# A change to a kernel

A Trainium2 kernel in raw Bass. Each change is traced through the code before it is run; then its result is given, and at the end why.

## The inputs

From the reference program:

~~~python
D_MODEL = 1024
BATCH = 1
SEQ = 1024
DEPTH = 1
DEC_BATCH = 8
DEC_SEQ = 1
PAST_LEN = 4096
PAGE_SIZE = 128
D_CONV = 512
CONV_W = 3
N_HEADS = 8
Q_LORA = 384
KV_LORA = 256
NOPE_DIM = 64
ROPE_DIM = 32
V_DIM = 64
QK_DIM = NOPE_DIM + ROPE_DIM
ROPE_BASE = 10000.0
ATTN_SCALE = QK_DIM ** -0.5
Q_BLOCK = 128
N_GROUPS = 4
EXP_PER_GROUP = 8
N_EXPERTS = N_GROUPS * EXP_PER_GROUP
TOP_K = 2
D_EXPERT = 512
MOE_BLOCK = 128
DN_ALPHA = (2 * DEPTH) ** 0.25
DN_BETA = (8 * DEPTH) ** -0.25
LN_EPS = 1e-5
RMS_EPS = 1e-6
_IN_SPLITS = (D_CONV, 2 * D_CONV, 3 * D_CONV, 3 * D_CONV + Q_LORA,
              3 * D_CONV + Q_LORA + KV_LORA, 3 * D_CONV + Q_LORA + KV_LORA + ROPE_DIM,
              3 * D_CONV + Q_LORA + KV_LORA + ROPE_DIM + D_MODEL)
IN_COLS = 3 * D_CONV + Q_LORA + KV_LORA + ROPE_DIM + 2 * D_MODEL
kernel_name = 'hybrid_conv_mla_hmoe_step'
~~~

The reference program's inputs, by name, type and shape:

~~~text
x_prompt: float32 [1, 1024, 1024]
x_sample: float32 [8, 1, 1024]
cache_ckv: float32 [1, 320, 128, 256]
cache_krope: float32 [1, 320, 128, 32]
state_conv: float32 [1, 8, 2, 512]
page_table: int32 [8, 32]
w_in: float32 [1, 1024, 4256]
conv_w: float32 [1, 3, 512]
q_norm_g: float32 [1, 384]
w_uq: float32 [1, 384, 768]
kv_norm_g: float32 [1, 256]
w_uk: float32 [1, 256, 8, 64]
w_uv: float32 [1, 256, 8, 64]
w_br_conv: float32 [1, 512, 1024]
w_br_attn: float32 [1, 512, 1024]
w_o: float32 [1, 1024, 1024]
ln1_g: float32 [1, 1024]
ln1_b: float32 [1, 1024]
router_w_group: float32 [1, 1024, 4]
router_b_group: float32 [1, 4]
router_w_expert: float32 [1, 1024, 32]
router_b_expert: float32 [1, 32]
w_gate: float32 [1, 32, 1024, 512]
w_up: float32 [1, 32, 1024, 512]
w_down: float32 [1, 32, 512, 1024]
ln2_g: float32 [1, 1024]
ln2_b: float32 [1, 1024]
~~~

## The kernel

This version passes the check below. Parts that the changes do not touch are left out, as marked.

~~~python
from contextlib import ExitStack
import numpy as np
import concourse.bass as bass
from concourse import mybir
F32 = mybir.dt.float32
I32 = mybir.dt.int32
U32 = mybir.dt.uint32
ALU = mybir.AluOpType
ACT = mybir.ActivationFunctionType
AX_X = mybir.AxisListType.X
ds = bass.ds
P = 128
D = 1024
SEQ = 1024
NS = 8
T = SEQ + NS
NT = SEQ // P + 1
KD = D // P
# ... lines 19 to 22 left out
NOPE, ROPE, VD = 64, 32, 64
# ... lines 24 to 28 left out
NLD = NPG // RT
# ... lines 30 to 32 left out
NE = NG * EG
FE = 512
ALPHA = 2.0 ** 0.25
LN_EPS, RMS_EPS = 1e-5, 1e-6
NOVER = (2 * T - 1) // P
NBLK = NE + NOVER
# ... lines 39 to 46 left out
def rows_of(t):
    return P if t < NT - 1 else NS
class Chain:
    def __init__(self, eng, sem):
        self.eng, self.sem, self.base, self.n = eng, sem, 0, 0
    def link(self, ins):
        self.n += 1
        ins.then_inc(self.sem, 1)
        self.eng.wait_ge(self.sem, self.base + self.n)
    def enter(self, i, per):
        self.base0, self.per, self.n0 = self.base + self.n, per, 0
        self.base, self.n = self.base0 + i * per, 0
    def leave(self, turns):
        assert self.n == self.per, (self.n, self.per)
        self.base, self.n = self.base0 + turns * self.per, 0
def build(nc, a):
    ctx = ExitStack()
    with ctx:
        def sem(name):
            return ctx.enter_context(nc.semaphore(name))
        arena = ctx.enter_context(nc.sbuf_tensor("arena", [P, 53200], F32))
        psum = ctx.enter_context(nc.psum_tensor("psum", [P, 8, 512], F32))
        ctx.enter_context(nc.allow_non_contiguous_dma(reason="small vectors laid out over partitions"))
        def at(off, *shape):
            n = int(np.prod(shape))
            v = arena[:, off:off + n]
            if len(shape) == 2:
                v = v.rearrange("p (a b) -> p a b", b=shape[1])
            if len(shape) == 3:
                v = v.rearrange("p (a b c) -> p a b c", b=shape[1], c=shape[2])
            return v
        class Zone:
            def __init__(self, lo, hi):
                self.o, self.hi = lo, hi
            def __call__(self, *shape):
                v = at(self.o, *shape)
                self.o += int(np.prod(shape))
                assert self.o <= self.hi, (self.o, self.hi)
                return v
        Z0, Z1, Z2, Z3, Z4, END = 0, 9216, 17472, 25664, 50240, 53200
        HALF_W = Z3 + 3 * KD * FE
        xT = at(Z0, KD, T)
        h_sb = at(Z0, NT, D)
# ... lines 90 to 154 left out
        z = Zone(cq_off, free3)
        gate_in = z(4, T)
        mT = at(Z1, KD, T)
        wo_sb = at(Z2, KD, D)
        z = Zone(HALF_W, Z4)
        xr = z(3, D)
        ln_t = z(2, D)
# ... lines 162 to 175 stand in the diff
        xg = z(2, D)
        xgT = z(2, KD, P)
        sig = z(FE)
        act_t = z(FE)
# ... lines 180 to 189 stand in the diff
        tri = z(P)
        small = z.o
        mask = z(P)
# ... lines 193 to 223 left out
        rsm = z(2, 4)
        bst = z(2, 6)
        mv = z(2, 2)
# ... lines 227 to 233 stand in the diff
        x_ld = [sem(f"x_ld{i}") for i in range(3)]
        xt_done = sem("xt_done")
        xt_act, xt_dve = sem("xt_act"), sem("xt_dve")
        w_ld = [sem(f"w_ld{i}") for i in range(6)]
# ... lines 238 to 247 left out
        NAT_OUT = [32 * ((NT - q + 1) // 2) for q in range(2)]
        nat_out = [sem("nat_out0"), sem("nat_out1")]
# ... lines 250 to 256 left out
        q_done, k_done = sem("q_done"), sem("k_done")
# ... lines 258 to 268 left out
        kn_ld = [[sem(f"kn_ld{p}{g}") for g in range(NLD)] for p in range(2)]
# ... lines 270 to 280 left out
        gate_ld, GATE_BASE = w_ld, (16, 16, 48, 16)
        sg_act = sem("sg_act")
        y_done, yc_dve, ya_dve, m_dve = sem("y_done"), sem("yc_dve"), sem("ya_dve"), sem("m_dve")
        ln1_ld = sem("ln1_ld")
        wo_done, r_dve, var_dve, sd_act = sem("wo_done"), sem("r_dve"), sem("var_dve"), sem("sd_act")
        h_dve, h_out = sem("h_dve"), sem("h_out")
        ht_done, ht_act, lg_done, lg_dve = sem("ht_done"), sem("ht_act"), sem("lg_done"), sem("lg_dve")
        pool_rt, sel_dve, gx_act = sem("pool_rt"), sem("sel_dve"), sem("gx_act")
        pos_done, oh_dve, tb_done, blk_dve = sem("pos_done"), sem("oh_dve"), sem("tb_done"), sem("blk_dve")
        we_ld = [[sem(f"we_ld{p}{m}") for m in range(3)] for p in range(2)]
        xg_ld = [sem("xg_ld0"), sem("xg_ld1")]
# ... lines 292 to 307 stand in the diff
        FB = 2
        def fill_ps(rows=P, lo=0):
            return psum[lo:lo + rows, FB:FB + 3, 0:SP3]
# ... lines 311 to 315 left out
        PRE_FILLS, N_FILLS = 24, 12 * 3 * KD
# ... lines 317 to 335 left out
        def _(sp):
            def load_x(t):
# ... lines 338 to 341 left out
                sp.dma_start(x_in[0:r, t % 3, :], src).then_inc(x_ld[t % 3], 16)
            for t in range(2):
                load_x(t)
            def load_w(slot, col, n=P, at_=0):
                sp.dma_start(wring[:, slot, :, at_:at_ + n], w_in[:, :, col:col + n]).then_inc(w_ld[slot], 16)
# ... lines 347 to 359 left out
            def load_head(h):
                sp.dma_start(wuq[:, :, 0:QK], w_uq[:, :, ds(h * QK, QK)]).then_inc(wuq_ld, 16)
                sp.dma_start(wuq[:, :, QK:QK + 16], w_uq[:, :, ds(h * QK + NOPE + 16, 16)]).then_inc(wuq_ld, 16)
# ... lines 363 to 374 left out
            for t in range(NT):
# ... lines 376 to 381 left out
                sp.dma_start(o1, nat[0:r, t % 2, 0:CL]).then_inc(nat_out[t % 2], 16)
                sp.dma_start(o2, nat[0:r, t % 2, CL:CL + ROPE]).then_inc(nat_out[t % 2], 16)
            with sp.Fori(0, NH // 2 - 1) as i:
                for par in range(2):
                    h = 2 * i + par
                    sp.wait_ge(k_done, h + 1)
# ... lines 388 to 390 left out
            sp.wait_ge(k_done, NH - 1)
# ... lines 392 to 406 left out
            def load_branch(j, par):
                for g, w in enumerate((w_bc, w_ba)):
                    sp.dma_start(wring[:, 2 * par + g, 0:4, :], w[:, :, ds(j * P, P)]).then_inc(wgate_ld[2 * par + g], 16)
                    sp.dma_start(gate_in[:, 2 * par + g, :], gates[ds(j, 1), g, :, :].rearrange("a p n -> (a p) n")).then_inc(gate_ld[2 * par + g], 16)
# ... lines 411 to 425 left out
            sp.wait_ge(m_dve, KD)
            def load_residual(t):
                src = a["x_prompt"][0, t * P:(t + 1) * P, :] if t < NT - 1 else a["x_sample"][:, 0, :]
                sp.dma_start(xr[0:rows_of(t), t % 3, :], src).then_inc(x_ld[t % 3], 16)
# ... lines 430 to 432 left out
            sp.dma_start(ln1g, a["ln1_g"][0].partition_broadcast(P)).then_inc(ln1_ld, 16)
            sp.dma_start(ln1b, a["ln1_b"][0].partition_broadcast(P)).then_inc(ln1_ld, 16)
            sp.dma_start(w_r[:, :, 0:NG], rw("router_w_group")).then_inc(ln1_ld, 16)
            sp.dma_start(w_r[:, :, NG:NG + NE], rw("router_w_expert")).then_inc(ln1_ld, 16)
# ... lines 437 to 443 stand in the diff
                    if used:
                        sp.wait_ge((g_done, u_done, d_done)[m], e - 1)
                    sp.dma_start(we[par][m], w).then_inc(we_ld[par][m], 16)
            load_expert(0, 0, used=False)
            for t in range(NT):
                sp.wait_ge(h_dve, t + 1)
# ... lines 450 to 463 stand in the diff
                with sp.Fori(0, NOVER) as o:
                    on = sp.value_load(ov_on[0:1, ds(o, 1)].bitcast(I32), min_val=0, max_val=1)
                    with sp.If(on):
                        e = sp.value_load(ov_e[0:1, ds(o, 1)].bitcast(I32), min_val=0, max_val=NE - 1)
# ... lines 468 to 484 stand in the diff
        @block.gpsimd
        def _(pool):
            pool.memset(ident, 0.0).then_inc(pool_const, 1)
# ... lines 488 to 493 left out
            pool.affine_select(out=ident, in_=ident, compare_op=ALU.not_equal, fill=1.0, base=0,
                               pattern=[[-1, P]], channel_multiplier=1).then_inc(pool_const, 1)
            pool.affine_select(out=mask, in_=mask, compare_op=ALU.is_ge, fill=NEG, base=0,
                               pattern=[[-1, P]], channel_multiplier=1).then_inc(pool_const, 1)
            pool.affine_select(out=tri, in_=tri, compare_op=ALU.is_gt, fill=0.0, base=0,
                               pattern=[[1, P]], channel_multiplier=-1).then_inc(pool_const, 1)
# ... lines 500 to 508 left out
            pool.dma_start(pt_i.bitcast(I32), a["page_table"].rearrange("b (g q) -> q (b g)", q=RT)).then_inc(idx_i, 16)
            pool.memset(sel, 1.0).then_inc(pool_sel, 1)
            pool.iota(row_i.bitcast(I32), pattern=[[0, 1]], base=0, channel_multiplier=1).then_inc(pool_sel, 1)
            pool.wait_ge(pool_sel, 1)
            RW = P // RT
            pool.affine_select(out=sel, in_=sel, compare_op=ALU.is_ge, fill=0.0, base=0, pattern=[[1, P]], channel_multiplier=-RW).then_inc(pool_sel, 1)
            pool.wait_ge(pool_sel, 3)
            pool.affine_select(out=sel, in_=sel, compare_op=ALU.is_ge, fill=0.0, base=RW - 1, pattern=[[-1, P]], channel_multiplier=RW).then_inc(pool_sel, 1)
# ... lines 517 to 519 left out
            kr_rows = a["cache_krope"][0].rearrange("n (s r) c -> (n s) (r c)", r=RT)
            def load_cache(b):
                for g in range(NLD):
# ... lines 523 to 531 stand in the diff
            load_cache(0)
            pool.wait_ge(ot_done, NQ)
            load_cache(1)
# ... lines 535 to 537 left out
            pool.wait_ge(small_left, OUT_LEFT)
            pool.wait_ge(ue_out, 32)
            pool.wait_ge(m_dve, KD)
# ... lines 541 to 581 stand in the diff
            pe.wait_ge(pool_const, NPC)
            for t in range(NT):
                r = rows_of(t)
                pe.wait_ge(x_ld[t % 3], 16 * (t // 3 + 1))
# ... lines 586 to 607 left out
            for n in range(NPRE):
# ... lines 609 to 612 left out
                else:
                    slot = n if n < SUM_KV else n - 1
                    pe.wait_ge(w_ld[slot], 48 if slot == 2 else 16)
# ... lines 616 to 621 left out
                if n == SUM_KV + 2:
                    pe.wait_ge(pool_sel, 4)
                    pe.wait_ge(idx_f, 1)
                    mm(psum[:, 7, 0:NS * NLD], sel, pt_f, start=True, stop=True).then_inc(idx_done, 1)
# ... lines 626 to 880 left out
            def router(t):
                r = rows_of(t)
                pe.wait_ge(h_dve, t + 1)
# ... lines 884 to 892 left out
                ins.then_inc(lg_done, 1)
            pe.wait_ge(m_dve, KD)
            pe.wait_ge(wuv_ld, 32)
            out_proj(0)
            pe.wait_ge(ln1_ld, 96)
# ... lines 898 to 903 left out
            mm(psum[:, 0, 0:NT * NE], tri, every(m12), start=True, stop=False)
            mm(psum[:, 0, 0:NT * NE], ones, every(cum[:, 0:NT, :]), start=False, stop=True)
            mm(psum[:, 1, 0:NE], ones, cum[:, NT, :], start=True, stop=True).then_inc(pos_done, 1)
            for n in range(2 * NT):
                r = rows_of(n % NT)
                pe.wait_ge(oh_dve, n // OH + 1)
                ins = mm(psum[:, 2, 0:NBLK], oh_row[0:r, n, :], oh_blk[0:r, n, :], start=(n == 0), stop=(n == 2 * NT - 1))
# ... lines 911 to 917 stand in the diff
                    ins = mm(psum[:, bank, :], xgT[:, xpar, k, :], w[:, k, :], start=(k == 0), stop=(k == KD - 1))
# ... lines 919 to 925 stand in the diff
                    for n in range(2):
                        ins = mm(psum[:, 5 + n, :], hhT[:, par, k, :], w[:, k, n * 512:(n + 1) * 512], start=(k == 0), stop=(k == 3))
                return ins
            def expert(e, half, par, first=False, last=False):
                pe.wait_ge(we_ld[par][0], 16 * half + 16)
# ... lines 931 to 934 left out
                pe.wait_ge(we_ld[par][1], 16 * half + 16)
                pe.wait_ge(hu_dve, e)
                up(3, we[par][1], par).then_inc(u_done, 1)
                if not last:
                    pe.wait_ge(xg_ld[1 - par], 16 * (half + par) + 16)
                    turn_block(1 - par).then_inc(te_done, 1)
                if not first:
                    pe.wait_ge(we_ld[1 - par][2], 16 * (half + par - 1) + 16)
                    pe.wait_ge(th_act, e)
                    pe.wait_ge(y_act, e - 1)
                    pe.wait_ge(y_dve, e - 1)
                    down(we[1 - par][2], 1 - par).then_inc(d_done, 1)
                pe.wait_ge(hu_dve, e + 1)
# ... lines 948 to 953 stand in the diff
            with pe.Fori(0, NE // 2 - 1) as i:
                expert(2 * i + 1, i, 1)
                expert(2 * i + 2, i + 1, 0)
            expert(NE - 1, NE // 2 - 1, 1, last=True)
            pe.wait_ge(we_ld[1][2], 16 * (NE // 2))
            pe.wait_ge(th_act, NE)
            pe.wait_ge(y_act, NE - 1)
            pe.wait_ge(y_dve, NE - 1)
            down(we[1][2], 1).then_inc(d_done, 1)
            pe.wait_ge(y_act, NE)
            pe.wait_ge(y_dve, NE)
            with pe.If(pe.value_load(ov_on[0:1, 0:1].bitcast(I32), min_val=0, max_val=1)):
                with pe.Fori(0, NOVER) as o:
                    on = pe.value_load(ov_on[0:1, ds(o, 1)].bitcast(I32), min_val=0, max_val=1)
                    with pe.If(on):
                        pe.wait_ge(ox_ld, 16 * o + 16)
                        pe.wait_ge(y_act, NE + o)
                        turn_block(0).then_inc(te_done, 1)
                        pe.wait_ge(te_act, NE + o + 1)
                        pe.wait_ge(ow_ld, 48 * o + 48)
# ... lines 974 to 976 left out
                        turn_hidden(0).then_inc(th_done, 1)
                        pe.wait_ge(th_act, NE + o + 1)
                        down(we[0][2], 0).then_inc(d_done, 1)
        @block.scalar
        def _(act):
# ... lines 982 to 986 left out
            for k, dsts in enumerate((((0, ckvT[:, 0, :]), (1, ckvT[:, 1, :])), ((4, cqT[:, 0, :]), (5, cqT[:, 1, :]), (6, cqT[:, 2, :])))):
                for n, dst in dsts:
                    act.wait_ge(proj_done, n + 1)
                    nc.scalar.copy(third(dst), bset(n % 2)).then_inc(setev[n % 2], 1)
                act.wait_ge(setev[1], (SUM_KV, SUM_Q)[k] // 2 + 1)
                nc.scalar.activation(rs[:, k, :], rs[:, k, :], ACT.Sqrt).then_inc(std_ready, 1)
            for t in range(NT):
                r = rows_of(t)
                if t < NQ:
                    act.wait_ge(v_done, t + 1)
                    nc.scalar.copy(v_sb[:, t, :, 0:VD], psum[:, t % 2, :].rearrange("p (h d) -> p h d", d=VD)).then_inc(v_act, 1)
                act.wait_ge(nat_done, t + 1)
                if t >= 2:
                    act.wait_ge(nat_out[t % 2], 32 * (t // 2))
                nc.scalar.copy(nat[0:r, t % 2, :], psum[0:r, 6 + t % 2, 0:CL + ROPE]).then_inc(nat_ev, 1)
            def take_qk(h, par):
                act.wait_ge(q_done, h + 1)
                nc.scalar.copy(third(qT[:, par, :]), fill_ps()).then_inc(fill_act, 1)
                act.wait_ge(k_done, h + 1)
                nc.scalar.copy(kT[0:NOPE, par, :], scores_ps[0:NOPE, :]).then_inc(k_act, 1)
# ... lines 1007 to 1038 left out
            def keys_left(b, g):
                act.wait_ge(kt_done, NKG * b + g + 1)
                nc.scalar.copy(kt_s[g // 2 % 2][:, 0, g % 2, :, :], psum[:, 0, :].rearrange("p (r n) -> p r n", n=P)).then_inc(kt_act, 1)
            def rope_turned(b, half):
                act.wait_ge(krt_done, 2 * b + half + 1)
                nc.scalar.copy(krt_s[:, half, :], psum[:, 5, :]).then_inc(krt_act, 1)
# ... lines 1045 to 1048 left out
            def probs_left(b):
                act.wait_ge(spt_done, b + 1)
                nc.scalar.copy(s_probT[:, 0:4, :, :].rearrange("p g q h -> p (g q h)"), psum[:, 6, :]).then_inc(spt_left, 1)
# ... lines 1052 to 1080 left out
            nc.scalar.activation(c_w[0:NS], c_dif[0:NS], ACT.Exp, scale=SCALE).then_inc(small_left, 1)
            act.wait_ge(ue_done, 1)
            nc.scalar.copy(uend_nat[0:10, :], psum[0:10, 1, :]).then_inc(ue_ev, 1)
            with act.Fori(0, KD // 2) as i:
                for par in range(2):
                    for g in range(2):
                        act.wait_ge(gate_ld[2 * par + g], GATE_BASE[2 * par + g] + 16 * i + 16)
                        nc.scalar.activation(gate_in[:, 2 * par + g, :], gate_in[:, 2 * par + g, :], ACT.Sigmoid).then_inc(sg_act, 1)
            for t in range(NT):
                r = rows_of(t)
                act.wait_ge(var_dve, t + 1)
                nc.scalar.activation(rsm[0:r, t % 2, 1:2], rsm[0:r, t % 2, 0:1], ACT.Sqrt).then_inc(sd_act, 1)
                act.wait_ge(ht_done, t + 1)
                if t >= 2:
                    act.wait_ge(lg_done, t - 1)
# ... lines 1096 to 1101 stand in the diff
                for n in banks:
                    ins = nc.scalar.copy(xgT[:, par, 4 * n:4 * n + 4, :].rearrange("p k n -> p (k n)"), psum[:, n, :])
                return ins
            def gate_sig():
# ... lines 1106 to 1123 stand in the diff
                if not last:
# ... lines 1125 to 1146 stand in the diff
                    with act.If(on):
                        act.wait_ge(te_done, NE + o + 1)
                        rows_turned(0, (0, 1)).then_inc(te_act, 1)
                        act.wait_ge(g_done, NE + o + 1)
                        gate_sig().then_inc(gs_act, 1)
                        act.wait_ge(th_done, NE + o + 1)
# ... lines 1153 to 1176 stand in the diff
        def _(dve):
            chain = Chain(dve, dve_chain)
            link = chain.link
            tt, stt = nc.vector.tensor_tensor, nc.vector.scalar_tensor_tensor
            for t in range(NT):
                r = rows_of(t)
# ... lines 1183 to 1195 left out
            for k, (xs, g, n, width, at_step) in enumerate(((ckvT, kvg, 2, CL, SUM_KV), (cqT, qg, 3, QL_, SUM_Q))):
                if k == 1:
# ... lines 1198 to 1204 left out
                    nc.vector.tensor_copy(pt_f, pt_i.bitcast(I32)).then_inc(idx_f, 1)
                    for c in range(3):
                        if c == 2:
                            dve.wait_ge(idx_done, 1)
                            nc.vector.tensor_scalar(cache_idx.bitcast(I32), psum[:, 7, 0:NS * NLD], float(P // RT), row_f, ALU.mult, ALU.add).then_inc(idx_ready, 1)
# ... lines 1210 to 1212 left out
                nc.vector.tensor_scalar(third(rs[:, k, :]), bset(1), 1.0 / width, RMS_EPS, ALU.mult, ALU.add).then_inc(setev[1], 1)
# ... lines 1214 to 1222 left out
            def rotate(h, par, pair):
# ... lines 1224 to 1227 left out
                tt(q[NOPE:QK, :], q[NOPE:QK, :], rope_tmp[NOPE:QK, :], ALU.add).then_inc(q_dve, 1)
# ... lines 1229 to 1396 left out
            ts = nc.vector.tensor_scalar
            def stats(v, r, s):
                link(nc.vector.bn_stats(bst[0:r, 0, :], v[:, 0:512]))
                link(nc.vector.bn_stats(bst[0:r, 1, :], v[:, 512:D]))
                link(nc.vector.bn_aggr(mv[0:r, s, :], bst[0:r]))
                return ts(rsm[0:r, s, 0:1], mv[0:r, s, 1:2], LN_EPS, None, ALU.add)
            def norm1(t):
# ... lines 1404 to 1414 left out
                tt(h_sb[0:r, t, :], v, ln1b[0:r], ALU.add).then_inc(h_dve, 1)
            def choose(t):
                r = rows_of(t)
                dve.wait_ge(lg_done, t + 1)
                lgt, let = psum[0:r, 6 + t % 2, 0:NG], psum[0:r, 6 + t % 2, NG:NG + NE]
                tt(lg[0:r, 0:NG], lgt, r_bias[0:r, 0:NG], ALU.add)
                tt(le[0:r], let, r_bias[0:r, NG:NG + NE], ALU.add).then_inc(lg_dve, 1)
# ... lines 1422 to 1435 left out
                tt(cum[:, t + 1, :], cum[:, t, :], m12[:, t, :], ALU.add).then_inc(sel_dve, 1)
                dve.wait_ge(sel_dve, t + 1)
            dve.wait_ge(ln1_ld, 96)
# ... lines 1439 to 1443 left out
            dve.wait_ge(pos_done, 1)
# ... lines 1445 to 1461 left out
            link(stt(out=r_d, in0=over_t(iota_f[:, 0:NE]), scalar=float(P), in1=r_pos, op0=ALU.mult, op1=ALU.add))
            link(tt(r_d, r_d, r_t, ALU.add))
            for k, m in enumerate((m1, m2)):
                link(tt(r_t, r_d, m, ALU.mult))
                link(nc.vector.tensor_reduce(d_f[:, k, :], r_t, AX_X, ALU.add))
            link(nc.vector.tensor_copy(slot_of.bitcast(I32), d_f))
            link(ts(row_i2.bitcast(I32), slot_of.bitcast(I32), P - 1, None, ALU.bitwise_and))
            link(ts(blk_i.bitcast(I32), slot_of.bitcast(I32), 7, None, ALU.logical_shift_right))
# ... lines 1470 to 1478 stand in the diff
                   wide(row_f2, P)[:, n:n + OH, :], ALU.is_equal).then_inc(oh_dve, 1)
            over_o = lambda v: v.rearrange("p (o e) -> p o e", o=1).broadcast_to([P, NOVER, NE])
            link(tt(o_cmp, over_o(total), iota_f[:, 0:NOVER].rearrange("p (o e) -> p o e", e=1).broadcast_to([P, NOVER, NE]), ALU.is_le))
# ... lines 1482 to 1497 stand in the diff
                dve.wait_ge(gm_dve, e + 1)
                dve.wait_ge(u_done, e + 1)
                tt(hid[:, par, :], act_t, psum[:, 3, :], ALU.mult).then_inc(hu_dve, 1)
# ... lines 1501 to 1524 stand in the diff
                    on = dve.value_load(ov_on[0:1, ds(o, 1)].bitcast(I32), min_val=0, max_val=1)
                    with dve.If(on):
                        dve.wait_ge(gs_act, NE + o + 1)
                        tt(act_t, sig, psum[:, 2, :], ALU.mult).then_inc(gm_dve, 1)
                        dve.wait_ge(gm_dve, NE + o + 1)
                        dve.wait_ge(u_done, NE + o + 1)
                        tt(hid[:, 0, :], act_t, psum[:, 3, :], ALU.mult).then_inc(hu_dve, 1)
# ... lines 1532 to 1546 stand in the diff
                link(nc.vector.reciprocal(rsm[0:r, s, 2:3], rsm[0:r, s, 1:2]))
# ... lines 1548 to 1554 stand in the diff
            for t in range(NT):
                if t + 1 < NT:
                    summed(t + 1)
# ... lines 1558 to 1561 left out
INS = ["x_prompt", "x_sample", "cache_ckv", "cache_krope", "state_conv", "page_table", "w_in", "conv_w", "q_norm_g",
# ... lines 1563 to 1567 left out
def rope_tables():
    pos = np.concatenate([np.arange(SEQ), np.full(NS, PAST)]).astype(np.float32)
    half = ROPE // 2
# ... lines 1571 to 1588 left out
~~~

## The check

Each version is built for the chip and then run in the instruction-level simulator with its race detector on. The run must end, and the outputs must be finite and agree with the reference within bounds. A version can fail by a data race, a semaphore race, a deadlock, NaN or inf, wrong values, a read of memory that it has not written, or a refusal by the build. The simulator fills memory that was never written with NaN and refuses most reads of bytes that still belong to an earlier tile. The race detector takes semaphore waits and drains, with what follows from them, as order. Queue order serves between TensorE's matmuls and transposes, except in the row-tile case below; on another engine it does not order a compute instruction's write after an earlier compute instruction's read, whatever the distance. It also counts as data races, when nothing orders them, two engines on one PSUM bank and 32-partition quadrant, reads included; two matmuls from different row tiles of one tiling mode into one bank and quadrant; and two Pool instructions in which different Q7 cores both read or both write the same 16 partitions, the cores being counted from each operand's start partition. A wait on an engine's compute instruction covers its earlier compute instructions. Most reads of SBUF or PSUM bytes last written under another tensor's name are refused, padding included.

## Change 1, to the kernel above

~~~diff
--- before.py
+++ after.py
@@ -162,14 +162,7 @@
         ln1g, ln1b = z(D), z(D)
         hT = z(2, KD, P)
         w_r = z(KD, NG + NE)
-        r_pos, r_d, r_t = z(NT, NE), z(NT, NE), z(NT, NE)
-        iota_i, iota_f = z(P), z(P)
-        oh_row = xr.rearrange("p a d -> p (a d)")[:, 0:2 * NT * P].rearrange("p (n c) -> p n c", c=P)
-        oh_blk = ln_t.rearrange("p a d -> p (a d)")[:, 0:2 * NT * NBLK].rearrange("p (n c) -> p n c", c=NBLK)
-        extra, skip, ob = z(NE), z(NE), z(2, NE)
-        o_cmp = z(NOVER, NE)
-        row_i2, blk_i = z(2, NT), z(2, NT)
-        row_f2, blk_f = z(2, NT), z(2, NT)
+        ah = z(2, D)
         z = Zone(Z3, Z4)
         we = [(z(KD, FE), z(KD, FE), z(4, D)) for _ in range(2)]
         z = Zone(Z1, Z3)
@@ -180,10 +173,16 @@
         hid = z(2, FE)
         hhT = z(2, 4, P)
         yo = z(2, D)
-        z = Zone(HALF_W, Z4)
-        y1, y2 = z(3, D), z(3, D)
-        fin = z(4, D)
-        ln2g, ln2b = z(D), z(D)
+        oh_at = z.o
+        oh_row = z(2 * NT, P)
+        oh_blk, oh_w = z(2 * NT, NBLK), z(2 * NT, NBLK)
+        r_pos, r_d, r_t = z(NT, NE), z(NT, NE), z(NT, NE)
+        extra, skip, ob = z(NE), z(NE), z(2, NE)
+        o_cmp = z(NOVER, NE)
+        row_i2, blk_i = z(2, NT), z(2, NT)
+        row_f2, blk_f = z(2, NT), z(2, NT)
+        fin = h_sb
+        ln2g, ln2b = at(oh_at, D), at(oh_at + D, D)
         z = Zone(Z4, END)
         ident = z(P)
         ones = z(P)
@@ -227,7 +226,9 @@
         wts, p_sum = z(2, NT), z(NT)
         d_f, slot_of = z(2, NT), z(2, NT)
         tok_i, tok_f = z(NT), z(NT)
-        blk_tok = z(NBLK)
+        iota_i, iota_f = z(P), z(P)
+        blk_tok, w_slot = z(NBLK), z(NBLK)
+        pad_row, blk_pad = z(1), z(NBLK)
         ov_f, ov_e, ov_on = z(NOVER), z(NOVER), z(NOVER)
         consts_in = sem("consts_in")
         pool_const = sem("pool_const")
@@ -292,16 +293,18 @@
         te_done, te_act, te_dve = sem("te_done"), sem("te_act"), sem("te_dve")
         g_done, u_done, gs_act, gm_dve, hu_dve = sem("g_done"), sem("u_done"), sem("gs_act"), sem("gm_dve"), sem("hu_dve")
         th_done, th_act, d_done, y_act, y_dve = sem("th_done"), sem("th_act"), sem("d_done"), sem("y_act"), sem("y_dve")
-        y_out = [sem("y_out0"), sem("y_out1")]
-        ow_ld, ox_ld, ov_out, fill_out = sem("ow_ld"), sem("ox_ld"), sem("ov_out"), sem("fill_out")
-        wt_rdy = sem("wt_rdy")
-        y1_act, sum_dve, nb_dve, n_act = sem("y1_act"), sem("sum_dve"), sem("nb_dve"), sem("n_act")
-        g_dve, f_pool = sem("g_dve"), sem("f_pool")
-        yg_ld, YG_BASE = xg_ld + kn_ld[0][0:1], [16 * (NE // 2)] * 2 + [32 * (NS // 2)]
-        f_out, F_BASE = nat_out + y_out, NAT_OUT + [16 * (NE // 2)] * 2
+        rows_out = sem("rows_out")
+        xg_clear = sem("xg_clear")
+        ow_ld, ox_ld, ov_out = sem("ow_ld"), sem("ox_ld"), sem("ov_out")
+        wt_rdy, ws_done, ws_dve = sem("wt_rdy"), sem("ws_done"), sem("ws_dve")
+        nb_dve, n_act = sem("nb_dve"), sem("n_act")
+        g_dve, f_pool, f_out = sem("g_dve"), sem("f_pool"), sem("f_out")
+        f_ld = x_ld + w_ld
+        F_BASE = [16 * 2 * (NT // 3)] * 3 + [b + 16 * (KD // 2) for b in GATE_BASE] + [16, 16]
+        ah_act, ah_out = sem("ah_act"), sem("ah_out")
         gates = nc.dram_tensor("gates", (KD, 2, P, T), F32).ap()
         h_rows = nc.dram_tensor("h_rows", (T, D), F32).ap()
-        y_slots = nc.dram_tensor("y_slots", (NBLK * P, D), F32).ap()
+        sums = nc.dram_tensor("sums", (T + P, D), F32).ap()
         block = ctx.enter_context(nc.Block())
         NQ = SEQ // P
         scores_ps = psum[:, 0:2, :].rearrange("p b n -> p (b n)")
@@ -437,7 +440,7 @@
             sp.dma_start(r_bias[:, 0:NG], a["router_b_group"][0].partition_broadcast(P)).then_inc(ln1_ld, 16)
             sp.dma_start(r_bias[:, NG:NG + NE], a["router_b_expert"][0].partition_broadcast(P)).then_inc(ln1_ld, 16)
             def weights(e):
-                one = lambda n: a[n][0, ds(e, 1)].rearrange("o (k p) n -> p (o k) n", p=P)
+                one = lambda n: a[n][0, ds(e, 1)].rearrange("o (p k) n -> p (o k) n", p=P)
                 return one("w_gate"), one("w_up"), one("w_down")
             def load_expert(e, par, used=True):
                 for m, w in enumerate(weights(e)):
@@ -450,14 +453,14 @@
                 sp.dma_start(h_rows[t * P:t * P + rows_of(t), :], h_sb[0:rows_of(t), t, :]).then_inc(h_out, 16)
                 if t + 3 < NT:
                     load_residual(t + 3)
-            sp.wait_ge(blk_dve, 1)
-            for q in range(2):
-                sp.wait_ge(xg_ld[q], 16)
+            sp.wait_ge(lg_done, NT)
+            sp.wait_ge(h_dve, NT)
+            sp.wait_ge(ah_out, 16 * NT)
             load_expert(1, 1, used=False)
             with sp.Fori(0, NE // 2 - 1) as i:
                 for par in range(2):
                     load_expert(2 * i + 2 + par, par)
-            sp.wait_ge(d_done, NE)
+            sp.wait_ge(ws_dve, 1)
             sp.dma_start(ln2g, a["ln2_g"][0].partition_broadcast(P)).then_inc(ln1_ld, 16)
             sp.dma_start(ln2b, a["ln2_b"][0].partition_broadcast(P)).then_inc(ln1_ld, 16)
             with sp.If(sp.value_load(ov_on[0:1, 0:1].bitcast(I32), min_val=0, max_val=1)):
@@ -468,17 +471,22 @@
                         sp.wait_ge(d_done, NE + o)
                         for m, w in enumerate(weights(e)):
                             sp.dma_start(we[0][m], w).then_inc(ow_ld, 16)
+                        sp.wait_ge(ov_out, 16 * o + 16)
+            sp.wait_ge(rows_out, 16 * NE)
+            sp.wait_ge(h_out, 16 * NT)
+            for t in range(NT):
+                r = rows_of(t)
+                sp.dma_start(fin[0:r, t, :], sums[t * P:t * P + r, :]).then_inc(f_ld[t], 16)
             for t in range(NT):
                 sp.wait_ge(f_pool, t + 1)
                 dst = a["y_prompt"][0, t * P:(t + 1) * P, :] if t < NT - 1 else a["y_sample"][:, 0, :]
-                sp.dma_start(dst, fin[0:rows_of(t), t % 4, :]).then_inc(f_out[t % 4], 16)
+                sp.dma_start(dst, fin[0:rows_of(t), t, :]).then_inc(f_out, 16)
             sp.wait_ge(h_out, 16 * NT)
             sp.wait_ge(ue_out, 32)
             sp.wait_ge(pass_out, 16)
             for q in range(2):
                 sp.wait_ge(nat_out[q], NAT_OUT[q])
-            for q in range(4):
-                sp.wait_ge(f_out[q], F_BASE[q] + 16 * ((NT - q + 3) // 4))
+            sp.wait_ge(f_out, 16 * NT)
             for q in range(2):
                 sp.wait_ge(gate_out[q], 16 * NH)
         N_CONST, NPC = 8, 9
@@ -523,9 +531,6 @@
                     off = bass.IndirectOffsetOnAxis(ap=cache_idx[:, b * NLD + g:b * NLD + g + 1].bitcast(U32), axis=0)
                     pool.indirect_dma_start(kn[b % 2][:, g, :, :].rearrange("p r c -> p (r c)"), None, ckv_rows, off).then_inc(kn_ld[b % 2][g], 16)
                     pool.indirect_dma_start(kr_in[b % 2][:, g, :], None, kr_rows, off).then_inc(kn_ld[b % 2][g], 16)
-            for o in range(NOVER):
-                pool.wait_ge(k_done, o // 2 + 1)
-                pool.dma_start(y_slots[(NE + o) * P:(NE + o + 1) * P, :], a["x_prompt"][0, 0:P, :]).then_inc(fill_out, 16)
             pool.wait_ge(idx_ready, 1)
             pool.wait_ge(o_dve, NQ * NH)
             pool.wait_ge(gate_out[0], 16 * NH)
@@ -541,41 +546,46 @@
             for v, c in ((m1, 0.0), (m2, 0.0), (m12, 0.0), (cum[:, 0, :], 0.0), (gx, 0.0), (lg, -3e38)):
                 pool.memset(v, c).then_inc(pool_rt, 1)
             pool.iota(iota_i.bitcast(I32), pattern=[[1, P]], base=0, channel_multiplier=0).then_inc(pool_rt, 1)
-            pool.iota(tok_i.bitcast(I32), pattern=[[P, NT]], base=0, channel_multiplier=1).then_inc(pool_rt, 1)
+            pool.iota(tok_i.bitcast(I32), pattern=[[P, NT]], base=1, channel_multiplier=1).then_inc(pool_rt, 1)
             def gather_block(blk, par, loaded):
                 off = bass.IndirectOffsetOnAxis(ap=blk_tok[:, blk:blk + 1].bitcast(U32), axis=0)
-                pool.indirect_dma_start(xg[:, par, :], None, h_rows, off).then_inc(loaded, 16)
+                pool.indirect_dma_start(xg[:, par, :], None, h_rows, off, bounds_check=T - 1, oob_is_err=False).then_inc(loaded, 16)
+            def add_rows(blk, par, out):
+                off = bass.IndirectOffsetOnAxis(ap=blk_tok[:, blk:blk + 1].bitcast(U32), axis=0)
+                pool.indirect_dma_start(sums, off, yo[:, par, :], None, compute_op=ALU.add).then_inc(out, 16)
+            pool.wait_ge(pos_done, 1)
+            pool.memset(xg, 0.0).then_inc(xg_clear, 1)
+            pool.wait_ge(xg_clear, 1)
             pool.wait_ge(blk_dve, 1)
             pool.wait_ge(h_out, 16 * NT)
-            for e in range(NE):
-                if e >= 2:
-                    pool.wait_ge(te_done, e - 1)
-                gather_block(e, e % 2, xg_ld[e % 2])
+            pool.wait_ge(ah_out, 16 * NT)
+            for e in range(NE + 4):
+                if e < NE:
+                    if e >= 2:
+                        pool.wait_ge(te_done, e - 1)
+                    gather_block(e, e % 2, xg_ld[e % 2])
+                if e >= 4:
+                    pool.wait_ge(y_act, e - 3)
+                    pool.wait_ge(y_dve, e - 3)
+                    if e >= 5:
+                        pool.wait_ge(rows_out, 16 * (e - 4))
+                    add_rows(e - 4, e % 2, rows_out)
             pool.wait_ge(te_done, NE)
+            pool.wait_ge(rows_out, 16 * NE)
             with pool.If(pool.value_load(ov_on[0:1, 0:1].bitcast(I32), min_val=0, max_val=1)):
                 for o in range(NOVER):
                     with pool.If(pool.value_load(ov_on[0:1, o:o + 1].bitcast(I32), min_val=0, max_val=1)):
                         if o > 0:
                             pool.wait_ge(te_done, NE + o)
                         gather_block(NE + o, 0, ox_ld)
+                        pool.wait_ge(y_act, NE + o + 1)
+                        add_rows(NE + o, 0, ov_out)
                         pool.wait_ge(ov_out, 16 * o + 16)
-                pool.wait_ge(blk_dve, 1)
-            pool.wait_ge(fill_out, 16 * NOVER)
-            for q in range(2):
-                pool.wait_ge(y_out[q], 16 * (NE // 2))
-            for t in range(NT + 3):
-                if t < NT:
-                    if t >= 3:
-                        pool.wait_ge(sum_dve, t - 2)
-                    r = rows_of(t)
-                    for k, y in enumerate((y1, y2)):
-                        off = bass.IndirectOffsetOnAxis(ap=slot_of[0:r, k, t:t + 1].bitcast(U32), axis=0)
-                        pool.indirect_dma_start(y[0:r, t % 3, :], None, y_slots, off).then_inc(yg_ld[t % 3], 16)
-                if t >= 3:
-                    r = rows_of(t - 3)
-                    v = fin[0:r, (t - 3) % 4, :]
-                    pool.wait_ge(g_dve, t - 2)
-                    pool.tensor_tensor(v, v, ln2b[0:r], ALU.add).then_inc(f_pool, 1)
+            pool.wait_ge(ln1_ld, 96 + 32)
+            for t in range(NT):
+                v = fin[0:rows_of(t), t, :]
+                pool.wait_ge(g_dve, t + 1)
+                pool.tensor_tensor(v, v, ln2b[0:rows_of(t)], ALU.add).then_inc(f_pool, 1)
         @block.tensor
         def _(pe):
             mm = nc.tensor.matmul
@@ -911,7 +921,7 @@
             ins.then_inc(tb_done, 1)
             def turn_block(par):
                 for k in range(KD):
-                    ins = nc.tensor.transpose(psum[:, k // 4, (k % 4) * P:(k % 4 + 1) * P], xg[:, par, k * P:(k + 1) * P], ident)
+                    ins = nc.tensor.transpose(psum[:, k // 4, (k % 4) * P:(k % 4 + 1) * P], xg[:, par, k:D:KD], ident)
                 return ins
             def up(bank, w, xpar):
                 for k in range(KD):
@@ -919,7 +929,7 @@
                 return ins
             def turn_hidden(par):
                 for k in range(4):
-                    ins = nc.tensor.transpose(psum[:, 4, k * P:(k + 1) * P], hid[:, par, k * P:(k + 1) * P], ident)
+                    ins = nc.tensor.transpose(psum[:, 4, k * P:(k + 1) * P], hid[:, par, k:FE:4], ident)
                 return ins
             def down(w, par):
                 for k in range(4):
@@ -948,6 +958,11 @@
                 pe.wait_ge(th_act, e)
                 turn_hidden(par).then_inc(th_done, 1)
             pe.wait_ge(blk_dve, 1)
+            pe.wait_ge(wt_rdy, 1)
+            for n in range(2 * NT):
+                r = rows_of(n % NT)
+                ins = mm(psum[:, 7, 0:NBLK], oh_row[0:r, n, :], oh_w[0:r, n, :], start=(n == 0), stop=(n == 2 * NT - 1))
+            ins.then_inc(ws_done, 1)
             pe.wait_ge(xg_ld[0], 16)
             turn_block(0).then_inc(te_done, 1)
             expert(0, 0, 0, first=True)
@@ -1096,6 +1111,11 @@
                 for n in range(2):
                     ins = nc.scalar.copy(hT[:, t % 2, 4 * n:4 * n + 4, 0:r], psum[:, 4 + n, :].rearrange("p (k n) -> p k n", n=P)[:, :, 0:r])
                 ins.then_inc(ht_act, 1)
+                if t >= 2:
+                    act.wait_ge(ah_out, 16 * (t - 1))
+                nc.scalar.mul(ah[0:r, t % 2, :], h_sb[0:r, t, :], ALPHA).then_inc(ah_act, 1)
+                act.wait_ge(ah_act, t + 1)
+                act.dma_start(sums[t * P:t * P + r, :], ah[0:r, t % 2, :]).then_inc(ah_out, 16)
             act.wait_ge(sel_dve, NT)
             nc.scalar.activation(gx, gx, ACT.Exp).then_inc(gx_act, 1)
             def rows_turned(par, banks):
@@ -1106,18 +1126,14 @@
                 return nc.scalar.activation(sig, psum[:, 2, :], ACT.Sigmoid)
             def hidden_turned(par):
                 return nc.scalar.copy(hhT[:, par, :, :].rearrange("p k n -> p (k n)"), psum[:, 4, :])
-            def slots_out(blk, par, out):
-                act.dma_start(y_slots[ds(blk * P, P), :], yo[:, par, :]).then_inc(out, 16)
-            def down_out(e, half, par, reuse=True):
+            def weighted(blk, par, n):
+                return nc.scalar.activation(yo[:, par, n * 512:(n + 1) * 512], psum[:, 5 + n, :], ACT.Copy, scale=w_slot[:, ds(blk, 1)])
+            def down_out(e, par, reuse=True):
                 act.wait_ge(d_done, e + 1)
                 if reuse:
-                    act.wait_ge(y_out[par], 16 * half)
-                nc.scalar.copy(yo[:, par, 0:512], psum[:, 5, :]).then_inc(y_act, 1)
-            def store(e, par):
-                act.wait_ge(y_act, e + 1)
-                act.wait_ge(y_dve, e + 1)
-                slots_out(e, par, y_out[par])
-            def act_expert(e, half, par, first=False, last=False, reuse=True):
+                    act.wait_ge(rows_out, 16 * (e - 1))
+                weighted(e, par, 0).then_inc(y_act, 1)
+            def act_expert(e, par, first=False, last=False, reuse=True):
                 act.wait_ge(g_done, e + 1)
                 act.wait_ge(gm_dve, e)
                 gate_sig().then_inc(gs_act, 1)
@@ -1125,22 +1141,21 @@
                     act.wait_ge(te_done, e + 2)
                     rows_turned(1 - par, (0,)).then_inc(te_act, 1)
                 if not first:
-                    down_out(e - 1, half + par - 1, 1 - par, reuse)
+                    down_out(e - 1, 1 - par, reuse)
                 act.wait_ge(th_done, e + 1)
                 hidden_turned(par).then_inc(th_act, 1)
-                if not first:
-                    store(e - 1, 1 - par)
             act.wait_ge(te_done, 1)
             rows_turned(0, (0,)).then_inc(te_act, 1)
-            act_expert(0, 0, 0, first=True)
-            with act.Fori(0, NE // 2 - 1) as i:
-                act_expert(2 * i + 1, i, 1)
-                act_expert(2 * i + 2, i + 1, 0)
-            act_expert(NE - 1, NE // 2 - 1, 1, last=True)
-            down_out(NE - 1, NE // 2 - 1, 1)
-            store(NE - 1, 1)
-            for q in range(2):
-                act.wait_ge(y_out[q], 16 * (NE // 2))
+            act_expert(0, 0, first=True)
+            act.wait_ge(ws_dve, 1)
+            act_expert(1, 1, reuse=False)
+            act_expert(2, 0, reuse=False)
+            with act.Fori(1, NE // 2 - 1) as i:
+                act_expert(2 * i + 1, 1)
+                act_expert(2 * i + 2, 0)
+            act_expert(NE - 1, 1, last=True)
+            down_out(NE - 1, 1)
+            act.wait_ge(rows_out, 16 * NE)
             with act.If(act.value_load(ov_on[0:1, 0:1].bitcast(I32), min_val=0, max_val=1)):
                 with act.Fori(0, NOVER) as o:
                     on = act.value_load(ov_on[0:1, ds(o, 1)].bitcast(I32), min_val=0, max_val=1)
@@ -1153,24 +1168,13 @@
                         hidden_turned(0).then_inc(th_act, 1)
                         act.wait_ge(d_done, NE + o + 1)
                         act.wait_ge(ov_out, 16 * o)
-                        nc.scalar.copy(yo[:, 0, 0:512], psum[:, 5, :])
-                        nc.scalar.copy(yo[:, 0, 512:D], psum[:, 6, :]).then_inc(y_act, 1)
-                        act.wait_ge(y_act, NE + o + 1)
-                        slots_out(NE + o, 0, ov_out)
-            act.wait_ge(wt_rdy, 1)
-            def weighted(t):
-                r, s = rows_of(t), t % 3
-                act.wait_ge(yg_ld[t % 3], YG_BASE[t % 3] + 32 * (t // 3) + 32)
-                nc.scalar.activation(y1[0:r, s, :], y1[0:r, s, :], ACT.Copy, scale=wts[0:r, 0, t:t + 1]).then_inc(y1_act, 1)
-            weighted(0)
-            weighted(1)
+                        weighted(NE + o, 0, 0)
+                        weighted(NE + o, 0, 1).then_inc(y_act, 1)
             for t in range(NT):
                 r = rows_of(t)
-                v = fin[0:r, t % 4, :]
+                v = fin[0:r, t, :]
                 act.wait_ge(var_dve, NT + t + 1)
                 nc.scalar.activation(rsm[0:r, t % 2, 1:2], rsm[0:r, t % 2, 0:1], ACT.Sqrt).then_inc(sd_act, 1)
-                if t + 2 < NT:
-                    weighted(t + 2)
                 act.wait_ge(nb_dve, t + 1)
                 nc.scalar.activation(v, v, ACT.Identity, bias=rsm[0:r, t % 2, 3:4], scale=rsm[0:r, t % 2, 2:3]).then_inc(n_act, 1)
         @block.vector
@@ -1470,9 +1474,9 @@
             link(nc.vector.tensor_copy(row_f2, row_i2.bitcast(I32)))
             link(nc.vector.tensor_copy(blk_f, blk_i.bitcast(I32)))
             wide = lambda v, c: v.rearrange("p k (t o) -> p (k t) o", o=1).broadcast_to([P, 2 * NT, c])
-            link(tt(oh_blk, iota_f[:, 0:NBLK].rearrange("p (o c) -> p o c", o=1).broadcast_to([P, 2 * NT, NBLK]), wide(blk_f, NBLK), ALU.is_equal))
+            link(tt(oh_w, iota_f[:, 0:NBLK].rearrange("p (o c) -> p o c", o=1).broadcast_to([P, 2 * NT, NBLK]), wide(blk_f, NBLK), ALU.is_equal))
             for k in range(2):
-                link(tt(oh_blk[:, k * NT:(k + 1) * NT, :], oh_blk[:, k * NT:(k + 1) * NT, :],
+                link(tt(oh_blk[:, k * NT:(k + 1) * NT, :], oh_w[:, k * NT:(k + 1) * NT, :],
                         tok_f.rearrange("p (t o) -> p t o", o=1).broadcast_to([P, NT, NBLK]), ALU.mult))
             for n in range(0, 2 * NT, OH):
                 tt(oh_row[:, n:n + OH, :], iota_f.rearrange("p (o c) -> p o c", o=1).broadcast_to([P, OH, P]),
@@ -1482,16 +1486,18 @@
             link(nc.vector.tensor_reduce(ov_f, o_cmp, AX_X, ALU.add))
             link(ts(ov_e.bitcast(I32), ov_f, float(NE - 1), None, ALU.min))
             link(ts(ov_on.bitcast(I32), iota_f[:, 0:NOVER], total[:, NE - 1:NE], None, ALU.is_lt))
+            link(ts(pad_row, tok_f[:, 0:1], float(T), None, ALU.add))
             dve.wait_ge(tb_done, 1)
-            nc.vector.tensor_copy(blk_tok.bitcast(I32), psum[:, 2, 0:NBLK]).then_inc(blk_dve, 1)
+            link(ts(blk_pad, psum[:, 2, 0:NBLK], 0.0, pad_row, ALU.is_equal, ALU.mult))
+            stt(out=blk_tok.bitcast(I32), in0=psum[:, 2, 0:NBLK], scalar=-1.0, in1=blk_pad, op0=ALU.add, op1=ALU.add).then_inc(blk_dve, 1)
             dve.wait_ge(gx_act, 1)
             e2 = gx[:, :, NG:NG + 1].rearrange("p t o -> p (t o)")
             link(nc.vector.tensor_reduce(p_sum, gx[:, :, 0:NG], AX_X, ALU.add))
             link(ts(wts[:, 0, :], e2, 1.0, None, ALU.add))
             link(tt(wts[:, 0, :], wts[:, 0, :], p_sum, ALU.mult))
             link(nc.vector.reciprocal(wts[:, 0, :], wts[:, 0, :]))
-            tt(wts[:, 1, :], wts[:, 0, :], e2, ALU.mult).then_inc(wt_rdy, 1)
-            dve.wait_ge(wt_rdy, 1)
+            link(tt(wts[:, 1, :], wts[:, 0, :], e2, ALU.mult))
+            tt(oh_w, oh_w, wide(wts, NBLK), ALU.mult).then_inc(wt_rdy, 1)
             def swiglu(e, par):
                 dve.wait_ge(gs_act, e + 1)
                 tt(act_t, sig, psum[:, 2, :], ALU.mult).then_inc(gm_dve, 1)
@@ -1501,24 +1507,33 @@
             def rows_right(e, par):
                 dve.wait_ge(te_done, e + 1)
                 nc.vector.tensor_copy(xgT[:, par, 4:8, :].rearrange("p k n -> p (k n)"), psum[:, 1, :]).then_inc(te_dve, 1)
-            def down_right(e, half, par):
+            def down_right(e, par, reuse=True):
                 dve.wait_ge(d_done, e + 1)
-                dve.wait_ge(y_out[par], 16 * half)
-                nc.vector.tensor_copy(yo[:, par, 512:D], psum[:, 6, :]).then_inc(y_dve, 1)
+                if reuse:
+                    dve.wait_ge(rows_out, 16 * (e - 1))
+                ts(yo[:, par, 512:D], psum[:, 6, :], w_slot[:, ds(e, 1)], None, ALU.mult).then_inc(y_dve, 1)
+            def dve_expert(e, par, reuse=True):
+                dve.wait_ge(th_done, e - 1)
+                swiglu(e, par)
+                rows_right(e + 1, 1 - par)
+                down_right(e - 1, 1 - par, reuse)
+            dve.wait_ge(ws_done, 1)
+            nc.vector.tensor_copy(w_slot, psum[:, 7, 0:NBLK]).then_inc(ws_dve, 1)
             rows_right(0, 0)
             swiglu(0, 0)
             rows_right(1, 1)
-            with dve.Fori(0, NE // 2 - 1) as i:
+            dve.wait_ge(ws_dve, 1)
+            swiglu(1, 1)
+            rows_right(2, 0)
+            down_right(0, 0, reuse=False)
+            dve_expert(2, 0, reuse=False)
+            with dve.Fori(1, NE // 2 - 1) as i:
                 for par in (1, 0):
-                    e, half = (2 * i + 1, i) if par else (2 * i + 2, i + 1)
-                    dve.wait_ge(th_done, e - 1)
-                    swiglu(e, par)
-                    rows_right(e + 1, 1 - par)
-                    down_right(e - 1, half + par - 1, 1 - par)
+                    dve_expert(2 * i + 1 if par else 2 * i + 2, par)
             dve.wait_ge(th_done, NE - 2)
             swiglu(NE - 1, 1)
-            down_right(NE - 2, NE // 2 - 1, 0)
-            down_right(NE - 1, NE // 2 - 1, 1)
+            down_right(NE - 2, 0)
+            down_right(NE - 1, 1)
             dve.wait_ge(th_done, NE)
             with dve.If(dve.value_load(ov_on[0:1, 0:1].bitcast(I32), min_val=0, max_val=1)):
                 with dve.Fori(0, NOVER) as o:
@@ -1532,15 +1547,8 @@
             dve.wait_ge(ln1_ld, 96 + 32)
             def summed(t):
                 r, s = rows_of(t), t % 2
-                v = fin[0:r, t % 4, :]
-                if t >= 4:
-                    dve.wait_ge(f_out[t % 4], F_BASE[t % 4] + 16 * (t // 4))
-                dve.wait_ge(yg_ld[t % 3], YG_BASE[t % 3] + 32 * (t // 3) + 32)
-                dve.wait_ge(y1_act, t + 1)
-                stt(out=v, in0=y2[0:r, t % 3, :], scalar=wts[0:r, 1, t:t + 1], in1=y1[0:r, t % 3, :], op0=ALU.mult, op1=ALU.add).then_inc(sum_dve, 1)
-                dve.wait_ge(sum_dve, t + 1)
-                link(stt(out=v, in0=h_sb[0:r, t, :], scalar=ALPHA, in1=v, op0=ALU.mult, op1=ALU.add))
-                stats(v, r, s).then_inc(var_dve, 1)
+                dve.wait_ge(f_ld[t], F_BASE[t] + 16)
+                stats(fin[0:r, t, :], r, s).then_inc(var_dve, 1)
             def factors(t):
                 r, s = rows_of(t), t % 2
                 dve.wait_ge(sd_act, NT + t + 1)
@@ -1548,7 +1556,7 @@
                 stt(out=rsm[0:r, s, 3:4], in0=mv[0:r, s, 0:1], scalar=-1.0, in1=rsm[0:r, s, 2:3], op0=ALU.mult, op1=ALU.mult).then_inc(nb_dve, 1)
             def scaled(t):
                 r = rows_of(t)
-                v = fin[0:r, t % 4, :]
+                v = fin[0:r, t, :]
                 dve.wait_ge(n_act, t + 1)
                 tt(v, v, ln2g[0:r], ALU.mult).then_inc(g_dve, 1)
             summed(0)
~~~

### Trace

1. Hunks in order.
 - Zones: `ah = z(2, D)` joins the HALF_W zone. The router scratch moves behind `yo` in the Z1 zone, `fin = h_sb`, and `ln2g`/`ln2b` lie over `oh_row`.
 - Small zone: `iota_*`, `w_slot`, `pad_row`, `blk_pad`.
 - Semaphores: single `rows_out`, `ah_out`, `f_out`; `f_ld` reuses `x_ld + w_ld`. DRAM `sums` is (T+P, D).
 - SP: weights as `(p k)`, a new guard before expert 1, final loads from `sums`.
 - Pool: base-1 token ids, bounded gathers, accumulating scatters, shorter tail.
 - PE: strided transposes, and a weight matmul into bank 7.
 - ACT: scaled rows of h sent to `sums`, weighted evacuation.
 - DVE: `oh_w`, padding indices, weighted right half, shorter LN2.

2. Space. NT=9, NE=32, NBLK=48, NOVER=16. In the HALF_W zone, 3072+2048+2048+2048+288+2048 = 11552 of 12288 floats. In the Z1 zone, 9216 up to the end of `yo`, then 2304+1728+864+128+512+72 = 5608, which ends at 24040, below 25664. Both fit. The small zone grows by 353 floats beyond the lines shown, and its total cannot be formed.

3. Overlays. `xg` lies on `mT` and `oh_row` on `wo_sb`. Pool runs `pool.wait_ge(pos_done, 1)` before `pool.memset(xg, 0.0)`, and DVE waits on `pos_done` before the scratch. PE issues `pos_done` after its out-projection matmuls, so the old readers are finished. `ln2g` and `ln2b` cover the first 2048 floats of `oh_row`; SP waits `ws_dve`, which follows PE's last `oh_row` read through `ws_done`. Ordered.

4. Does expert 1's load overwrite live bytes? `we[1]` begins at HALF_W. SP waits `lg_done` NT (`hT`, `w_r` read), `h_dve` NT (`xr`, `ln_t`, `ln1g`, `ln1b` read), and `ah_out` 16*NT. The last is the total of all nine stores, so no partial count can meet it. This place closes.

5. Weight layout. `(p k)` puts feature 8p+k on partition p, chunk k. `xg[:, par, k:D:KD]` takes columns 8p+k. For down, row 4p+k pairs with `hid[:, par, k:FE:4]`. The products agree.

6. Padding indices. The one-hot matmul gives token+1, or 0 for padding. `pad_row` = row+1+T. `blk_tok` is therefore token for real rows and T+row for padding, at most T+127, inside T+P and unique within a block. Gathers use `bounds_check=T - 1`, leaving padding rows at zero or stale finite data; `w_slot` is 0 there.

7. Bank 7 and the weights. `choose(7)` reads bank 7 on DVE. PE's new matmul waits `wt_rdy`, a later DVE instruction. DVE evacuates after `ws_done`, ACT waits `ws_dve` before `act_expert(1, ...)`, and DVE waits `ws_dve` itself. Ordered.

8. The scatter pipeline. At e=4 Pool waits `y_act` 1 and `y_dve` 1, then issues add 0. At e=5 it waits `rows_out` 16 before add 1, at e=20 it waits 256 before add 16, and at e=35 it waits 496 before add 31. One accumulate is in flight at a time, so the shared counter is exact. ACT's `act.wait_ge(rows_out, 16 * (e - 1))` for expert e asks for add e-2, the previous user of that half of `yo`; expert 2 needs 16, expert 16 needs 240. Parities agree, `(e-4)%2 == e%2`. No cycle appears: add e-4 needs only PE's expert e-3, and ACT first needs it for `down_out(e-2)`.

9. The new ACT stores:
 `act.wait_ge(ah_out, 16 * (t - 1))`
 `nc.scalar.mul(ah[0:r, t % 2, :], h_sb[0:r, t, :], ALPHA).then_inc(ah_act, 1)`
 `act.wait_ge(ah_act, t + 1)`
 `act.dma_start(sums[...], ah[0:r, t % 2, :]).then_inc(ah_out, 16)`
 The read of `h_sb` follows `ht_done`, and the DMA follows the mul. What protects `ah` on reuse?
 - t=0: no wait, store 0 from slot 0.
 - t=1: no wait, store 1 from slot 1. Nothing makes store 1 await store 0.
 - t=2: wait `ah_out` ≥ 16, then overwrite slot 0. Stores 0 and 1 may both be in flight, each adding up to 16 to the same semaphore.
 Can 16 arrive without store 0 complete? Store 0 may have 10 increments and store 1 6. The Trainium skill, on DMA, states that this wait can pass early when two DMAs in flight share one semaphore, and asks for one semaphore per slot; it also says completion is not FIFO per issuing engine. ACT queue order does not help.

10. Does another wait order store 0 before t=2? In the printed lines ACT waits `var_dve`, `ht_done` and `lg_done`, none of which depend on `ah_out`. SP's `ah_out` wait comes after all. The same happens at t=5: `ah_out` ≥ 64 while stores 3 and 4 are open, and at t=8: 112 while stores 6 and 7 are open. The code elsewhere splits such counters by slot, as in `nat_out[t % 2]`. The suspicion stands: different increments can meet the wait, with an unordered write to `ah` behind it.

11. `sums` rows T to T+127. ACT writes rows 0 to T-1 only. `add_rows` passes no `bounds_check` and accumulates padding rows into T+row, so the DMA reads bytes nothing wrote. This may be a second fault, never-written DRAM, or NaN kept in rows that no output loads; it is met only at add 0, after the nine stores.

12. Tail. `F_BASE`: `x_ld` has 6 loads each, 96; the gate semaphores add 64; the last two 16. Nine semaphores serve nine tiles. `fin` over `h_sb` is loaded after `rows_out` 16*NE and `h_out` 16*NT, and overflow adds are awaited through `ov_out`. `f_out` is awaited only in total. Closes.

13. Weighing. The `ah_out` wait at t=2 comes first in time, and its ambiguity exists on every schedule where nothing separates stores 0 and 1, which the printed code never does. The read of unwritten dump rows comes later. The forecast is a semaphore race on `ah_out`, with a data race on `ah` as its other face and the dump rows as the next candidate.

Verdict before the run: it fails with a semaphore race (chance of passing: 10 in 100).

### Result

The version failed with a semaphore race.

~~~text
SemaphoreRace: Activation (I-6136) waits for semaphore $253 ah_out >= 16, which can be met by Activation (I-6120) (incremented it to 16) and also by Activation (I-6128) (incremented it to 32): on hardware the wait may pass after either.
~~~

## Trying a fix

Steps 9 and 10 found it: I-6136 is the wait at t=2, I-6120 and I-6128 are stores 0 and 1 on $253 `ah_out`. A store must wait for its predecessor; this needs no new semaphore. Step 11's unwritten rows are filled as well.

~~~diff
--- before.py
+++ after.py
@@ -559,5 +559,5 @@
             pool.wait_ge(blk_dve, 1)
             pool.wait_ge(h_out, 16 * NT)
-            pool.wait_ge(ah_out, 16 * NT)
+            pool.wait_ge(ah_out, 16 * (NT + 1))
             for e in range(NE + 4):
                 if e < NE:
@@ -1112,9 +1112,11 @@
                     ins = nc.scalar.copy(hT[:, t % 2, 4 * n:4 * n + 4, 0:r], psum[:, 4 + n, :].rearrange("p (k n) -> p k n", n=P)[:, :, 0:r])
                 ins.then_inc(ht_act, 1)
-                if t >= 2:
-                    act.wait_ge(ah_out, 16 * (t - 1))
                 nc.scalar.mul(ah[0:r, t % 2, :], h_sb[0:r, t, :], ALPHA).then_inc(ah_act, 1)
                 act.wait_ge(ah_act, t + 1)
+                if t >= 1:
+                    act.wait_ge(ah_out, 16 * t)
                 act.dma_start(sums[t * P:t * P + r, :], ah[0:r, t % 2, :]).then_inc(ah_out, 16)
+            act.wait_ge(ah_out, 16 * NT)
+            act.dma_start(sums[T:T + P, :], a["x_prompt"][0, 0:P, :]).then_inc(ah_out, 16)
             act.wait_ge(sel_dve, NT)
             nc.scalar.activation(gx, gx, ACT.Exp).then_inc(gx_act, 1)
~~~

Before store t, ACT waits for 16*t, so one store is in flight and each count names one transfer. Multiplication t follows the wait for store t-2, so `ah` keeps both slots. SP's 144 stays exact because the fill is issued after it; Pool waits for 160. No semaphore or space is added. The remaining risk is a hidden fault in the accumulating scatters, the layouts or an overlay on left-out lines, so passing is likely but not certain. Chance of passing: 70 in 100.

The patched version passed the check.

The run confirms that the counts on `ah_out` are now unambiguous; no chip ran it. The patch cures the fault with more order than needed, giving up two stores in flight. "A store must wait for its predecessor" is too strong: one semaphore per `ah` slot would also do. The fill of rows T to T+127 passed along with it.

## Why change 1 failed

What decides it is order: where a wait counts transfers, an increment that it did not count is safe only when it comes after that wait or after the increments that it counted. Store 1 came after neither. The Trainium skill's DMA page adds the remedy of one semaphore per in-flight slot.

Before the change ACT had no `ah`, and outside the overflow branch its stores out of `yo` counted per slot on `y_out[par]`. On a chip the multiply could rewrite slot 0 while store 0 still reads it, leaving wrong rows in `sums` (not run).

The trace in hindsight. The forecast was right, by the real cause. Steps 9 and 10 decided it; the thresholds 64 at t=5 and 112 at t=8 recount correctly.

Step 11 did not show as a failure of the check. From the printed lines `add_rows` does reach some of the rows T to T+127, which nothing had written, but the first message came before that, and the patched version fills them. The final loads stop at row T-1, so those rows reach no output.

The sums in steps 2, 8 and 12 recount correctly. The patched version keeps the `ov_out` waits of step 12 and passes, but nothing shows whether the run entered the overflow branch.

To carry over. When a change lets several transfers be open on one semaphore, whatever their direction or the number of slots, look at each wait for the increments that it does not count. Unless such an increment comes after the wait or after the increments that the wait counts, the threshold names no particular transfer.
